# A change to a kernel

A Trainium2 kernel in raw Bass. Each change is traced through the code before it is run; then its result is given, and at the end why.

## The inputs

From the reference program:

~~~python
D_MODEL = 1024
BATCH = 1
SEQ = 1024
DEPTH = 1
CTX_LEN = 256
GRID_W = 64
POOL_WIDTH = D_MODEL
POOL_GROUPS = 4
POOL_GROUP_DIM = POOL_WIDTH // POOL_GROUPS
POOL_WINDOWS = (2, 4, 8, 16)
N_HEADS = 16
QK_NOPE = 128
QK_ROPE = 64
V_DIM = 128
Q_LORA = 256
KV_LORA = 128
MLA_WIDTH = N_HEADS * V_DIM
ROPE_THETA = 10000.0
Q_BLOCK = 128
NORM_EPS = 1e-6
IN_SPLITS = (POOL_WIDTH, POOL_WIDTH, Q_LORA, KV_LORA + QK_ROPE, MLA_WIDTH, D_MODEL, D_MODEL)
IN_WIDTH = sum(IN_SPLITS)
kernel_name = "hybrid_pool_mla_prefix_dit_block"
_drawn_inputs = setup_inputs
def setup_inputs(seed: int = 0) -> dict:
    key = jax.random.key(seed)
    ks = jax.random.split(key, 20)
    f32 = jnp.float32
    n = lambda k, shape, s: jax.random.normal(k, shape, f32) * s
    return {
        "x": n(ks[0], (BATCH, SEQ, D_MODEL), 1.0),
        "c": n(ks[1], (BATCH, D_MODEL), 1.0),
        "ctx": n(ks[2], (BATCH, CTX_LEN, D_MODEL), 1.0),
        "c_ctx": n(ks[3], (D_MODEL,), 1.0),
        "ada_w": n(ks[4], (DEPTH, D_MODEL, 3 * D_MODEL), D_MODEL ** -0.5),
        "ada_b": n(ks[5], (DEPTH, 3 * D_MODEL), 0.02),
        "norm_g": 1.0 + n(ks[6], (DEPTH, D_MODEL), 0.05),
        "w_in": n(ks[7], (DEPTH, D_MODEL, IN_WIDTH), D_MODEL ** -0.5),
        "b_gate": n(ks[8], (DEPTH, 2 * D_MODEL), 0.02),
        "w_pool": n(ks[9], (DEPTH, POOL_GROUPS, POOL_GROUP_DIM, POOL_GROUP_DIM), POOL_GROUP_DIM ** -0.5),
        "pool_scale": 1.0 + n(ks[10], (DEPTH, POOL_WIDTH), 0.1),
        "q_norm_g": 1.0 + n(ks[11], (DEPTH, Q_LORA), 0.05),
        "w_qb": n(ks[12], (DEPTH, Q_LORA, N_HEADS * (QK_NOPE + QK_ROPE)), Q_LORA ** -0.5),
        "kv_norm_g": 1.0 + n(ks[13], (DEPTH, KV_LORA), 0.05),
        "w_kvb": n(ks[14], (DEPTH, KV_LORA, N_HEADS * (QK_NOPE + V_DIM)), KV_LORA ** -0.5),
        "w_proj_pool": n(ks[15], (DEPTH, POOL_WIDTH, D_MODEL), POOL_WIDTH ** -0.5),
        "w_proj_mla": n(ks[16], (DEPTH, MLA_WIDTH, D_MODEL), MLA_WIDTH ** -0.5),
        "w_out": n(ks[17], (DEPTH, D_MODEL, D_MODEL), D_MODEL ** -0.5),
        "final_g": 1.0 + n(ks[18], (D_MODEL,), 0.05),
    }
def setup_inputs(seed=0):
    import zlib
    import numpy as np
    out = dict(_drawn_inputs(seed))
    spreads = {}
    factors = {'ctx': 8.0,
     'ada_b': 4.093,
     'norm_g': 2.679,
     'b_gate': 8.0,
     'q_norm_g': 8.0,
     'kv_norm_g': 8.0}
    for name, (base, spread) in spreads.items():
        noise = np.random.default_rng([zlib.crc32(name.encode()), seed]).standard_normal(out[name].shape)
        drawn = base * np.exp(spread * noise) if base else spread * noise
        out[name] = __import__('jax').numpy.asarray(drawn.astype(out[name].dtype))
    for name, factor in factors.items():
        out[name] = (out[name] * factor).astype(out[name].dtype)
    return out
~~~

## The kernel

This version passes the check below. Parts that the changes do not touch are left out, as marked.

~~~python
from contextlib import ExitStack
import concourse.bass as bass
from concourse import mybir
F32 = mybir.dt.float32
F32R = mybir.dt.float32r
BF16 = mybir.dt.bfloat16
ACT = mybir.ActivationFunctionType
ALU = mybir.AluOpType
AX_X = mybir.AxisListType.X
P = 128
D = 1024
KT = D // P
SEQ = 1024
CTX = 256
XT = SEQ // P
CT = CTX // P
KEYS = SEQ + CTX
NKT = KEYS // P
HALF = 512
NHALF = SEQ // HALF
QT = HALF // P
HEADS = 16
PAIRS = HEADS // 2
NOPE = 128
ROPE = 64
RH = ROPE // 2
VD = 128
QL = 256
QLT = QL // P
KVL = 128
LORA = QL + KVL + ROPE
MLA = HEADS * VD
WINDOWS = (2, 4, 8, 16)
GROUPS = len(WINDOWS)
PAD = max(WINDOWS) // 2
UW = SEQ + 2 * PAD
EPS = 1e-6
SCALE = float(NOPE + ROPE) ** -0.5
O_U = 0
O_GP = O_U + D
O_QA = O_GP + D
O_KV = O_QA + QL
O_GM = O_KV + KVL + ROPE
O_MP = O_GM + MLA
O_MM = O_MP + D
R_ADAB, R_NG, R_BG, R_PS, R_QG, R_C, R_CC, R_END = 0, 24, 32, 48, 56, 58, 66, 74
class Chip:
    pass
def mm3(nc, out, ah, al, bh, bl, first, last):
    nc.tensor.matmul(out, ah, bh, start=first, stop=False)
    nc.tensor.matmul(out, ah, bl, start=False, stop=False)
    return nc.tensor.matmul(out, al, bh, start=False, stop=last)
def loaded_as(nc, ctx, raw_name, name, shape):
# ... lines 54 to 59 stand in the diff
    nc.gpsimd.wait_ge(k.wH_rdy, n + 1)
    nc.gpsimd.tensor_tensor(k.wL[:, slot, :], k.wst[:, slot, :], k.wH[:, slot, :].bitcast(F32),
                            ALU.subtract).then_inc(k.wL_rdy, 1)
def stage_tokens(nc, k):
    GT = [(0, QT), (QT, QT), (XT, CT)]
    NG = len(GT)
    XB = 3
    XS = 6
    AS = 4
    assert XT + CT - XS == GT[0][1]
    with ExitStack() as ctx:
        def sb(name, shape, dt=F32):
            return ctx.enter_context(nc.sbuf_tensor(name, shape, dt))
        def sem(name):
            return ctx.enter_context(nc.semaphore(name))
        with ExitStack() as place:
            k.wH, k.wL = (place.enter_context(nc.sbuf_tensor(n, [P, 2, D], F32R)) for n in ("wH", "wL"))
        xs = sb("xs", [P, XS, D])
        vecs = sb("vecs", [R_END, P])
        junk = sb("junk", [P, D], BF16)
        wlH = sb("wlH", [P, KT, LORA], F32R)
        wl_raw, wlL = loaded_as(nc, ctx, "wl_raw", "wlL", [P, KT, LORA])
        vec4, hcH = loaded_as(nc, ctx, "vec4", "hcH", [P, KT, CTX])
        hcL = sb("hcL", [P, KT, CTX], F32R)
        htmp = sb("htmp", [P, 2, HALF])
        kcos = sb("kcos", [P, XT, RH])
        ksin = sb("ksin", [P, XT, RH])
        kvg = sb("kvg", [P, KVL])
        condT = sb("condT", [P, 2 * KT])
        cond = k.cond
        cond4 = sb("cond4", [P, KT, 4], F32R)
        modp = sb("modp", [P, 2 * KT, 2])
        mod = sb("mod", [P, 2 * KT, 2])
        gain = sb("gain", [P, KT, 2])
        ssq = sb("ssq", [P, XT + CT])
        rst = sb("rst", [P, XT + CT])
        rstd = sb("rstd", [P, XT + CT])
        lms = sb("lms", [P, XT + CT, 2])
        lsd = sb("lsd", [P, XT + CT, 2])
        lrs = sb("lrs", [P, XT + CT, 2])
        qn = sb("qn", [P, 2, QL])
        cn = sb("cn", [P, 2, KVL])
        rp1 = sb("rp1", [P, 2, ROPE])
        rp2 = sb("rp2", [P, 2, ROPE])
        kr = sb("kr", [P, 2, ROPE])
        krH = sb("krH", [P, 2, 2, ROPE], F32R)
# ... lines 106 to 113 stand in the diff
        ps_v = pb("ps_v")
        ps_x.append(ps_v)
        ps_row = [ps_p[0], ps_p[1], ps_t, ps_u]
        vec_in = sem("vec_in")
        tab_in = sem("tab_in")
        ada_in = [sem(f"ada_in{j}") for j in range(AS)]
        x_in = [sem(f"x_in{j}") for j in range(XS)]
        wl_in = sem("wl_in")
        vt_ps = sem("vt_ps")
        vt_rdy = sem("vt_rdy")
        th_rdy = sem("th_rdy")
        cond_rdy = sem("cond_rdy")
        ada_used = sem("ada_used")
        cond4H_rdy = sem("cond4H_rdy")
        cond4_rdy = sem("cond4_rdy")
        adaH_rdy = sem("adaH_rdy")
        adaL_rdy = sem("adaL_rdy")
        row_act = sem("row_act")
        row_dve = sem("row_dve")
        ada_ps = sem("ada_ps")
        modp_rdy = sem("modp_rdy")
        mod_rdy = sem("mod_rdy")
        gain_rdy = sem("gain_rdy")
        ssq_rdy = sem("ssq_rdy")
        rst_rdy = sem("rst_rdy")
        rstd_rdy = sem("rstd_rdy")
        xn_rdy = sem("xn_rdy")
        x_ps = sem("x_ps")
        hH_rdy = sem("hH_rdy")
        ht_rdy = sem("ht_rdy")
        hL_rdy = sem("hL_rdy")
        wlH_rdy = sem("wlH_rdy")
        wlL_rdy = sem("wlL_rdy")
        p_ps = sem("p_ps")
        lms_rdy = sem("lms_rdy")
        lsd_rdy = sem("lsd_rdy")
        lrs_rdy = sem("lrs_rdy")
        rope_step = sem("rope_step")
        lat_rdy = sem("lat_rdy")
        latH_rdy = sem("latH_rdy")
        latL_rdy = sem("latL_rdy")
        t_ps = sem("t_ps")
        tH_rdy = sem("tH_rdy")
        tL_rdy = sem("tL_rdy")
        block = ctx.enter_context(nc.Block())
        def x_tile(t):
            return k.x[t * P:(t + 1) * P, :] if t < XT else k.ctx[(t - XT) * P:(t - XT + 1) * P, :]
        def hslice(g, ft):
            t0, n = GT[g]
            if t0 < XT:
                return k.hH[:, ft, t0 * P:(t0 + n) * P], k.hL[:, ft, t0 * P:(t0 + n) * P], n * P
            return hcH[:, ft, :], hcL[:, ft, :], n * P
        def ada_slot(t, kt):
            s = kt % AS
            return t[:, 2 * s:2 * s + 2, :].rearrange("p a b -> p (a b)")
        @block.sync
        def _(sp):
# ... lines 171 to 204 left out
        def _(act):
            def ada_hi(kt):
                act.wait_ge(ada_in[kt % AS], 16 * (kt // AS + 1))
                nc.scalar.activation(ada_slot(k.hH, kt), ada_slot(k.h_raw, kt), ACT.Copy).then_inc(adaH_rdy, 1)
# ... lines 209 to 224 left out
            def modulate(g):
# ... lines 226 to 228 left out
                for ft in range(KT):
                    act.wait_ge(x_ps, KT * g + ft + 1)
                    hi, _, n = hslice(g, ft)
                    j = int(g == NG - 1)
                    nc.scalar.activation(hi, ps_x[(KT * g + ft) % XB][:, 0:n], ACT.Identity, scale=gain[:, ft, j:j + 1],
# ... lines 234 to 236 left out
            def latent_stats(t):
                act.wait_ge(p_ps, t + 1)
                ps = ps_p[t % 2]
# ... lines 240 to 261 left out
            def latent_T_hi(t):
                act.wait_ge(t_ps, t + 1)
                c = slice(t * P, (t + 1) * P)
# ... lines 265 to 303 left out
        def _(dve):
            nc.vector.memset(k.eps[:], EPS)
            dve.wait_ge(vt_ps, 1)
            nc.vector.tensor_copy(k.vt[:, 0:R_END], ps_v[:, 0:R_END]).then_inc(vt_rdy, 1)
# ... lines 308 to 325 left out
            def modulate(g):
                for ft in range(KT):
# ... lines 328 to 333 left out
                    j = int(g == NG - 1)
                    nc.vector.tensor_scalar(htmp[:, ft % 2, 0:n], ps_x[i % XB][:, 0:n], gain[:, ft, j:j + 1],
                                            mod[:, ft, j:j + 1], ALU.mult, ALU.add).then_inc(ht_rdy, 1)
# ... lines 337 to 340 left out
            def latents(t):
                s = t % 2
                a = 0 if t < XT else 1
                ps = ps_p[s]
# ... lines 345 to 379 left out
            def latents_T_lo(t):
                c = slice(t * P, (t + 1) * P)
# ... lines 382 to 390 left out
            for kt in range(KT):
# ... lines 392 to 394 left out
                nc.vector.tensor_tensor(ada_slot(k.hL, kt), ada_slot(k.h_raw, kt), ada_slot(k.hH, kt).bitcast(F32),
# ... lines 396 to 429 left out
        def _(pool):
            def modulated_lo(g):
                for ft in range(KT):
                    i = KT * g + ft
                    pool.wait_ge(ht_rdy, i + 1)
# ... lines 435 to 437 left out
            for g in range(NG):
                modulated_lo(g)
            pool.wait_ge(x_ps, NG * KT)
# ... lines 441 to 443 left out
        def _(pe):
            pe.wait_ge(vec_in, 16 * 8)
            nc.tensor.transpose(ps_v[:, 0:R_END], vecs[:], k.ident[0:R_END, 0:R_END]).then_inc(vt_ps, 1)
            pe.wait_ge(cond4_rdy, 1)
            for kt in range(KT):
                pe.wait_ge(adaL_rdy, kt + 1)
                for c in range(4):
                    cc = slice(c * HALF, (c + 1) * HALF)
                    nc.tensor.matmul(ps_row[c][0:4, :], cond4[:, kt, :], ada_slot(k.hH, kt)[:, cc], start=(kt == 0),
                                     stop=False)
                    last = nc.tensor.matmul(ps_row[c][0:4, :], cond4[:, kt, :], ada_slot(k.hL, kt)[:, cc],
                                            start=False, stop=(kt == KT - 1))
                last.then_inc(ada_used, 1)
            def transposes(g, ft):
                t0, n = GT[g]
                if ft == 0:
                    pe.wait_ge(xn_rdy, t0 + n)
                i = KT * g + ft
                if i >= XB:
                    pe.wait_ge(ht_rdy, i - XB + 1)
                for t in range(t0, t0 + n):
                    last = nc.tensor.transpose(ps_x[i % XB][:, (t - t0) * P:(t - t0 + 1) * P],
                                               xs[:, t % XS, ft * P:(ft + 1) * P], k.ident[:])
                last.then_inc(x_ps, 1)
            def project(t, g=None):
                w = LORA if t < XT else LORA - QL
                hi, lo = (k.hH, k.hL) if t < XT else (hcH, hcL)
                c = slice(t * P, (t + 1) * P) if t < XT else slice((t - XT) * P, (t - XT + 1) * P)
                if t >= 2:
                    pe.wait_ge(lat_rdy, t - 1)
                for kt in range(KT):
                    if t == 0:
                        pe.wait_ge(wlL_rdy, kt + 1)
                        pe.wait_ge(hL_rdy, kt + 1)
                    last = mm3(nc, ps_p[t % 2][:, 0:w], hi[:, kt, c], lo[:, kt, c], wlH[:, kt, LORA - w:],
                               wlL[:, kt, LORA - w:], kt == 0, kt == KT - 1)
                    if kt == KT - 1:
                        last.then_inc(p_ps, 1)
                    if g is not None:
                        transposes(g, kt)
            def turn(t):
                s = t % 2
                pe.wait_ge(latL_rdy, t + 1)
                if t:
                    pe.wait_ge(tL_rdy, t)
                if t < XT:
                    for i in range(QLT):
                        nc.tensor.transpose(ps_t[:, i * P:(i + 1) * P], qn[:, s, i * P:(i + 1) * P], k.ident[:])
                nc.tensor.transpose(ps_t[:, 2 * P:3 * P], cn[:, s, :], k.ident[:])
                nc.tensor.transpose(ps_t[:, 3 * P:4 * P], krH[:, s, :, :].rearrange("p a b -> p (a b)").bitcast(F32),
                                    k.ident[:])
                nc.tensor.transpose(ps_u[:, 0:P], krL[:, s, :, :].rearrange("p a b -> p (a b)").bitcast(F32),
                                    k.ident[:]).then_inc(t_ps, 1)
            for ft in range(XB):
                transposes(0, ft)
            pe.wait_ge(row_act, 1)
            pe.wait_ge(row_dve, 1)
            for o in range(2 * KT):
                last = nc.tensor.transpose(ps_ada[:, 4 * o:4 * o + 4],
                                           vec4[0:4, :, :].rearrange("p a b -> p (a b)")[:, o * P:(o + 1) * P],
                                           k.ident[0:4, 0:4])
            last.then_inc(ada_ps, 1)
            for ft in range(XB, KT):
                transposes(0, ft)
            for t in range(XT + CT):
                if t == QT:
                    pe.wait_ge(hL_rdy, 2 * KT)
                if t == XT:
                    pe.wait_ge(hL_rdy, 3 * KT)
# ... lines 513 to 518 stand in the diff
                      k.w_qb[:, bass.ds(h * (NOPE + ROPE), NOPE + ROPE)].rearrange("(a p) n -> p a n", p=P)
                      ).then_inc(k.wq_in[slot], 16)
    nc.sync.dma_start(k.wkv_st[:, slot, :], k.w_kvb[:, bass.ds(h * (NOPE + VD), NOPE + VD)]
                      ).then_inc(k.wq_in[slot], 16)
def load_rope(nc, k, half):
    c = slice(half * HALF, (half + 1) * HALF)
    nc.sync.dma_start(k.cs[:, 0, :], k.qcos_d[:, c]).then_inc(k.cs_in, 16)
    nc.sync.dma_start(k.cs[:, 1, :], k.qsin_d[:, c]).then_inc(k.cs_in, 16)
def stage_gates(nc, k):
    G_PER = HEADS // GROUPS
    G0 = KT
    GP0 = G0 + GROUPS * (G_PER + 1)
    MM0, MP0, PA0 = GP0 + KT, GP0 + 2 * KT, GP0 + 3 * KT
    UNITS = PA0 + KT
    GM = 2 * KT
    G_USES = 2 * G_PER + 4
    GPM = GM + GROUPS * G_USES
    MMM = GPM + 2 * KT
    GPH = KT + GROUPS * (G_PER + 3)
    assert UNITS % 2 == 0 and GM % 4 == 0 and G_USES % 4 == 0
    with ExitStack() as ctx:
        def sb(name, shape, dt=F32):
            return ctx.enter_context(nc.sbuf_tensor(name, shape, dt))
        def sem(name):
            return ctx.enter_context(nc.semaphore(name))
        wst, w_in = k.wst, k.w_in_sem
        wH, wL = k.wH, k.wL
        for name in ("wH", "wL"):
            sb(name + "_place", [P, 2, D])
        with ExitStack() as place:
            for name, shape in (("wq_st", [P, 2, QLT, NOPE + ROPE]), ("wkv_st", [P, 2, NOPE + VD]), ("cs", [P, 2, HALF])):
                k.__dict__[name] = place.enter_context(nc.sbuf_tensor(name, shape, F32))
        pA = sb("pA", [P, UW])
        pB = sb("pB", [P, UW])
        inv = sb("inv", [P, SEQ])
        up = sb("up", [P, KT, UW])
        dH = sb("dH", [P, 2, SEQ], F32R)
        dL = sb("dL", [P, 2, SEQ], F32R)
# ... lines 557 to 567 stand in the diff
        ones_rdy = sem("ones_rdy")
        gate_in = [sem("gate_in0"), sem("gate_in1")]
        gate_sum = sem("gate_sum")
        gate_ps = sem("gate_ps")
        gate_rdy = sem("gate_rdy")
        th_rdy = sem("th_rdy2")
        stored = k.stored
        inv_in = sem("inv_in")
        win = sem("win")
        d_rdy = sem("d_rdy")
        dH_rdy = sem("dH_rdy")
        dL_rdy = sem("dL_rdy")
        zp_rdy = sem("zp_rdy")
        zpH_rdy = sem("zpH_rdy")
        zpL_rdy = sem("zpL_rdy")
        thp_in = [sem("thp_in0"), sem("thp_in1")]
        block = ctx.enter_context(nc.Block())
        def w_cols(c0):
            return k.w_in[:, bass.ds(c0, P)].rearrange("(a p) n -> p a n", p=P)
        @block.sync
        def _(sp):
            def load(slot, src):
                sp.dma_start(wst[:, slot, :].rearrange("p (a n) -> p a n", a=KT), src).then_inc(w_in[slot], 16)
            with sp.Fori(1, KT // 2) as i:
                for b in range(2):
                    sp.wait_ge(wL_rdy, 2 * i + (b - 1))
                    load(b, w_cols((2 * i + b) * P + O_U))
            for g in range(GROUPS):
                if g:
                    sp.wait_ge(d_rdy, 2 * g)
                sp.dma_start(inv[:], k.pool_inv[g:g + 1, :].to_broadcast([P, SEQ])).then_inc(inv_in, 16)
                n = G0 + (G_PER + 1) * g
                with sp.Fori(0, G_PER // 2) as i:
                    for b in range(2):
                        sp.wait_ge(wL_rdy, 2 * i + (n + b - 1))
                        load((n + b) % 2, w_cols((2 * i + (G_PER * g + b)) * P + O_GM))
                n += G_PER
                sp.wait_ge(wL_rdy, n - 1)
                sp.dma_start(wst[:, n % 2, 0:2 * 2 * P].rearrange("p (a n) -> p a n", a=2),
                             k.w_pool[g].rearrange("(a p) n -> p a n", p=P)).then_inc(w_in[n % 2], 16)
            def pair(i, n0, off):
                for b in range(2):
                    sp.wait_ge(wL_rdy, 2 * i + (n0 + b - 1))
                    load(b, w_cols((2 * i + b) * P + off))
            for n0, off in ((GP0, O_GP), (MM0, O_MM)):
                with sp.Fori(0, KT // 2) as i:
                    pair(i, n0, off)
            sp.wait_ge(dL_rdy, KT)
            for kt in range(2):
                sp.dma_start((pA, pB)[kt][:, 0:D], k.ada_w[kt * P:(kt + 1) * P, 2 * D:3 * D]).then_inc(gate_in[kt], 16)
            with sp.Fori(0, KT // 2 - 1) as i:
                pair(i, MP0, O_MP)
# ... lines 620 to 631 left out
            for b in range(2):
                sp.wait_ge(wL_rdy, PA0 + b - 1)
# ... lines 634 to 636 left out
            with sp.Fori(0, KT // 2 - 1) as i:
                for b in range(2):
                    pool_tanh(i, b)
                    sp.wait_ge(wL_rdy, 2 * i + (PA0 + b + 1))
# ... lines 641 to 648 left out
        def _(pool):
            nc.gpsimd.memset(up[:, :, 0:PAD], 0.0)
            nc.gpsimd.memset(up[:, :, PAD + SEQ:UW], 0.0).then_inc(pads, 1)
            for n in range(2, UNITS):
                pool.wait_ge(used, n - 1)
                split_weights(nc, k, n % 2, n)
        @block.scalar
        def _(act):
            for g in range(GROUPS):
                for q in range(G_PER):
                    for h in range(2):
                        m = GM + G_USES * g + 2 * q + h
                        act.wait_ge((half_ps, used)[h], (KT + (G_PER + 3) * g, G0 + (G_PER + 1) * g)[h] + q + 1)
                        if g or q:
                            act.wait_ge(ev_dve, m - 1 if q else m - 5)
                        nc.scalar.activation(th[:, h, :], bank[m % 4][:], ACT.Tanh, scale=0.5).then_inc(th_rdy, 1)
# ... lines 665 to 667 left out
                    if q in (1, 2):
                        j = 2 * g + q - 1
                        act.wait_ge(d_rdy, j + 1)
                        if g:
                            act.wait_ge(used, G0 + (G_PER + 1) * g)
                        nc.scalar.activation(dH[:, q - 1, :], (pA if g % 2 else pB)[:, 0:SEQ], ACT.Copy
                                             ).then_inc(dH_rdy, 1)
            with act.Fori(0, KT // 2) as i:
                for b in range(2):
                    for h in range(2):
                        act.wait_ge((half_ps, used)[h], 2 * i + ((GPH, GP0)[h] + b + 1))
                        act.wait_ge(ev_dve, 4 * i + (GPM + 2 * b + h - 1))
                        nc.scalar.activation(th[:, h, :], bank[2 * b + h][:], ACT.Tanh, scale=0.5).then_inc(th_rdy, 1)
            act.wait_ge(zp_rdy, 2 * KT)
            for seg, (dst, bg) in enumerate(((k.th_d, KT), (k.thp_d, 0))):
                for j in range(KT):
                    for h in range(2):
                        r = seg * 2 * KT + 2 * j + h
                        act.wait_ge((half_ps, used)[h], (GPH, GP0)[h] + (seg + 1) * KT + j + 1)
                        act.wait_ge(stored[h], 16 * (HEADS + seg * KT + j))
                        nc.scalar.activation(ob[:, h, :], bank[r % 4][:], ACT.Tanh, scale=0.5,
# ... lines 689 to 691 left out
            act.wait_ge(used, PA0)
            for kt in range(KT):
                nc.scalar.activation(k.hH[:, kt, :], up[:, kt, PAD:PAD + SEQ], ACT.Copy).then_inc(zpH_rdy, 1)
# ... lines 695 to 701 left out
        def _(dve):
            nc.vector.memset(ones[:], 1.0).then_inc(ones_rdy, 1)
            dve.wait_ge(pads, 1)
            with dve.Fori(0, KT // 2) as i:
                for b in range(2):
                    for h in range(2):
                        dve.wait_ge((half_ps, used)[h], 2 * i + (b + 1))
                        nc.vector.tensor_copy(up[:, bass.ds(2 * i + b, 1), PAD + h * HALF:PAD + (h + 1) * HALF],
                                              bank[2 * b + h][:].unsqueeze(1)).then_inc(ev_dve, 1)
# ... lines 711 to 736 left out
            for g in range(GROUPS):
                for q in range(G_PER):
                    for h in range(2):
# ... lines 740 to 744 left out
                        nc.vector.scalar_tensor_tensor(out=ob[:, h, :], in0=th[:, h, :], scalar=1.0,
                                                       in1=bank[m % 4][:], op0=ALU.add, op1=ALU.mult
# ... lines 747 to 756 left out
                        pool_tile(g, 2 * g + q)
                for dt in range(2):
                    for h in range(2):
                        m = GM + G_USES * g + 2 * G_PER + 2 * dt + h
                        dve.wait_ge(*((used, G0 + (G_PER + 1) * (g + 1)) if dt and h else
                                      (half_ps, KT + (G_PER + 3) * g + G_PER + 2 * dt + h + 1)))
                        nc.vector.tensor_scalar(up[:, 2 * g + dt, PAD + h * HALF:PAD + (h + 1) * HALF], bank[m % 4][:],
                                                k.vt[:, R_PS + 2 * g + dt:R_PS + 2 * g + dt + 1], None,
                                                ALU.mult).then_inc(ev_dve, 1)
            for h in range(2):
                dve.wait_ge(stored[h], 16 * HEADS)
            with dve.Fori(0, KT // 2) as i:
                for b in range(2):
                    for h in range(2):
                        a = 2 * b + h
                        dve.wait_ge(th_rdy, 4 * i + (2 * HEADS + a + 1))
                        nc.vector.scalar_tensor_tensor(out=ob[:, h, :], in0=th[:, h, :], scalar=1.0,
                                                       in1=bank[a][:], op0=ALU.add, op1=ALU.mult).then_inc(ev_dve, 1)
                        dve.wait_ge(ev_dve, 4 * i + (GPM + a + 1))
                        t = up[:, bass.ds(2 * i + b, 1), PAD + h * HALF:PAD + (h + 1) * HALF]
                        nc.vector.scalar_tensor_tensor(out=t, in0=t, scalar=0.5, in1=ob[:, h, :].unsqueeze(1),
                                                       op0=ALU.mult, op1=ALU.mult).then_inc(zp_rdy, 1)
            for kt in range(KT):
                dve.wait_ge(gate_in[kt % 2], 16 * (kt // 2 + 1))
                row, c = (pA, pB)[kt % 2][:, 0:D], k.cond[:, kt, 0:1]
                if kt:
                    dve.wait_ge(gate_sum, kt)
                    nc.vector.scalar_tensor_tensor(out=inv[:], in0=row, scalar=c, in1=inv[:], op0=ALU.mult,
                                                   op1=ALU.add).then_inc(gate_sum, 1)
                else:
                    nc.vector.tensor_scalar(inv[:], row, c, None, ALU.mult).then_inc(gate_sum, 1)
            for kt in range(KT):
                dve.wait_ge(zpH_rdy, kt + 1)
                nc.vector.tensor_tensor(k.hL[:, kt, :], up[:, kt, PAD:PAD + SEQ], k.hH[:, kt, :].bitcast(F32),
                                        ALU.subtract).then_inc(zpL_rdy, 1)
            dve.wait_ge(gate_ps, 1)
            nc.vector.scalar_tensor_tensor(out=k.gateT[:], in0=ps_gate[:],
                                           scalar=0.5, in1=k.vt[:, R_ADAB + 2 * KT:R_ADAB + 3 * KT],
                                           op0=ALU.mult, op1=ALU.add).then_inc(gate_rdy, 1)
            with dve.Fori(0, KT // 2) as i:
                for b in range(2):
                    for h in range(2):
                        a = 2 * b + h
                        dve.wait_ge((half_ps, used)[h], 2 * i + ((GPH, GP0)[h] + 3 * KT + b + 1))
                        dve.wait_ge(thp_in[h], 32 * i + 16 * (b + 1))
                        dve.wait_ge(stored[h], 32 * i + 16 * (HEADS + 2 * KT + b))
                        nc.vector.scalar_tensor_tensor(out=ob[:, h, :], in0=th[:, h, :], scalar=1.0,
                                                       in1=bank[a][:], op0=ALU.add, op1=ALU.mult).then_inc(ev_dve, 1)
        @block.tensor
        def _(pe):
            def unit(slot, n, b0, free=None, free_at=0):
                pe.wait_ge(wL_rdy, n + 1)
# ... lines 809 to 826 stand in the diff
                with pe.Fori(0, G_PER // 2) as i:
                    for b in range(2):
                        unit((n + b) % 2, 2 * i + (n + b), 2 * b, ev_dve, 4 * i + (m + 2 * b - 3))
                n, m = n + G_PER, m + 2 * G_PER
                pe.wait_ge(wL_rdy, n + 1)
                pe.wait_ge(dL_rdy, 2 * g + 2)
                for dt in range(2):
                    for h in range(2):
                        pe.wait_ge(ev_dve, m + 2 * dt + h - 3)
                        for kt in range(2):
                            w = slice(kt * 2 * P + dt * P, kt * 2 * P + (dt + 1) * P)
                            c = slice(h * HALF, (h + 1) * HALF)
                            last = mm3(nc, bank[2 * dt + h][:], wH[:, n % 2, w], wL[:, n % 2, w], dH[:, kt, c],
                                       dL[:, kt, c], kt == 0, kt == 1)
                        last.then_inc(used if dt and h else half_ps, 1)
            units(GP0, ev_dve, GPM - 3)
            pe.wait_ge(ev_dve, MMM)
            for b in range(2):
                unit(b, MM0 + b, 2 * b)
            units(MM0, ev_act, -3, first=1)
            units(MP0, ev_act, 2 * KT - 3)
            pe.wait_ge(ev_act, 4 * KT)
            pe.wait_ge(ones_rdy, 1)
            pe.wait_ge(gate_sum, KT)
            for o in range(KT):
                last = nc.tensor.matmul(ps_gate[:, o:o + 1], inv[:, o * P:(o + 1) * P], ones[:], start=True, stop=True)
            last.then_inc(gate_ps, 1)
            pe.wait_ge(wL_rdy, PA0 + 1)
            for kt in range(KT):
                pe.wait_ge(zpL_rdy, kt + 1)
                for h in range(2):
                    w, c = slice(kt * P, (kt + 1) * P), slice(h * HALF, (h + 1) * HALF)
                    last = mm3(nc, bank[h][:], wH[:, 0, w], wL[:, 0, w], k.hH[:, kt, c], k.hL[:, kt, c],
                               kt == 0, kt == KT - 1)
                    if kt == KT - 1:
                        last.then_inc((half_ps, used)[h], 1)
            unit(1, PA0 + 1, 2)
            units(PA0, ev_dve, MMM - 3, first=1)
QCHUNKS = ((0, 512), (512, 1024), (1024, KEYS))
QKT = (((0, 1, 2), (3, 4), (5, 6), (7, 8, 9)),
       ((0, 1, 2), (3, 4, 5), (6, 7), (8, 9)),
       ((0, 1, 2), (3, 4, 5), (6, 7), (8, 9)),
       ((0, 1), (2, 3), (4, 5, 6), (7, 8, 9)))
M_PRO = 4
TAIL = ("R", "o", "y0", "y1", "y2", "y3", "y4", "R last", "y5", "o last", "y6", "y7",
        "h0", "h1", "h2", "h3", "h4", "h5", "h6", "h7")
def unit_products(j, kind):
    y = kind != "first"
    last = kind == "last"
    prev = ["R", "o"] * (y or j > 1)
    if j == 0:
        return [["rope"], prev, ["turn", "q"], ["absorb"]]
# ... lines 879 to 904 left out
def stage_attention(nc, k):
# ... lines 906 to 908 left out
    with ExitStack() as ctx:
        def sb(name, shape, dt=F32):
            return ctx.enter_context(nc.sbuf_tensor(name, shape, dt))
        def sem(name):
            return ctx.enter_context(nc.semaphore(name))
        with ExitStack() as place:
            k.wo_raw, k.woL = loaded_as(nc, place, "wo_raw", "woL", [P, KT, D])
            k.woH = place.enter_context(nc.sbuf_tensor("woH", [P, KT, D], F32R))
# ... lines 917 to 946 left out
        ps_s = ctx.enter_context(nc.psum_tensor("ps_s", [P, 3 * 512], F32))
        ps_pt = [ctx.enter_context(nc.psum_tensor(f"ps_pt{b}", [P, HALF], F32)) for b in range(2)]
        ps_o = ctx.enter_context(nc.psum_tensor("ps_o", [P, HALF], F32))
        ps_m = [ctx.enter_context(nc.psum_tensor(f"ps_m{b}", [P, HALF], F32)) for b in range(2)]
# ... lines 951 to 984 left out
        block = ctx.enter_context(nc.Block())
# ... lines 986 to 1011 left out
        def _(sp):
# ... lines 1013 to 1053 left out
            for b in range(2):
                f = slice(b * KT // 2, (b + 1) * KT // 2)
# ... lines 1056 to 1125 left out
        def _(act):
# ... lines 1127 to 1152 left out
            def rope_hi(r, half):
                act.wait_ge(tq_rdy, r + 1)
                c = slice(half * HALF, (half + 1) * HALF)
# ... lines 1156 to 1252 left out
        def _(dve):
            def lo(out, x, hi):
                return nc.vector.tensor_tensor(out, x, hi.bitcast(F32), ALU.subtract)
            def small(name, at, b, half=0, slot=0, hi=None, unit=None):
# ... lines 1257 to 1265 left out
                elif name == "R":
                    dve.wait_ge(m_ps, at + 1)
                    dve.wait_ge(sg_in, 16 * (unit + 1))
# ... lines 1269 to 1283 left out
            def rope_lo(r, half):
                dve.wait_ge(q2H_rdy, r + 1)
                c = slice(half * HALF, (half + 1) * HALF)
# ... lines 1287 to 1291 left out
            def maximum(u, j, qt, c):
                n = 4 * u + qt
                dve.wait_ge(s_chunk[c], n + 1)
                last = nc.vector.tensor_reduce(mx[:, j % 2, qt, c:c + 1], ps_s[:, slice(*QCHUNKS[c])], AX_X, ALU.max)
# ... lines 1296 to 1311 left out
            def body(i, kind):
                for j in range(4):
# ... lines 1314 to 1317 left out
                    def filler(name):
# ... lines 1319 to 1324 left out
                        small(name, at, b, half=(j + 1) % 2, slot=(j // 2 + 1) % 2, hi=hi, unit=w)
# ... lines 1326 to 1358 left out
            def tail(n):
                name = TAIL[n].split()[0]
                small(name, TAIL0 + n, (TAIL0 + n) % 2, unit=v if "last" in TAIL[n] else v - 1)
                if name[0] in "yh":
                    if name in ("y0", f"y{KT // 2}"):
                        dve.wait_ge(th_in_sem[int(name != "y0")], 16)
                    c = slice((name[0] == "h") * HALF, ((name[0] == "h") + 1) * HALF)
# ... lines 1366 to 1382 left out
        def _(pe):
            def small(name, at, b, half=0, slot=0, unit=None, ju=None):
# ... lines 1385 to 1391 left out
                elif name == "absorb":
                    for kt in range(QLT):
                        w = slice(kt * P, (kt + 1) * P)
                        last = mm3(nc, ps[:, w], opH[:, w], opL[:, w], opH[:, 2 * P:3 * P], opL[:, 2 * P:3 * P],
                                   True, True)
                elif name == "q":
                    for kt in range(QLT):
                        w = slice(kt * P, (kt + 1) * P)
                        c = slice(half * HALF, (half + 1) * HALF)
                        last = mm3(nc, ps[:], wcH[:, slot, w], wcL[:, slot, w], k.qnH[:, kt, c], k.qnL[:, kt, c],
                                   kt == 0, kt == QLT - 1)
                elif name == "rope":
                    for kt in range(QLT):
                        c = slice(half * HALF, (half + 1) * HALF)
                        last = mm3(nc, ps[:], wrH[:, kt, :, :].rearrange("p a b -> p (a b)"),
                                   wrL[:, kt, :, :].rearrange("p a b -> p (a b)"), k.qnH[:, kt, c], k.qnL[:, kt, c],
                                   kt == 0, kt == QLT - 1)
                elif name == "R":
                    pe.wait_ge(rinv_rdy, unit + 1)
# ... lines 1411 to 1413 left out
                elif name == "o":
                    pe.wait_ge(opL_rdy, unit + 1)
                    last = mm3(nc, ps[:], wvH[:, slot, :], wvL[:, slot, :], opH[:], opL[:], True, True)
                else:
                    y_half = int(name[0] == "h")
                    w = slice(int(name[1]) * P, (int(name[1]) + 1) * P)
                    for hp in range(2):
                        last = mm3(nc, ps[:], wpH[:, hp, w], wpL[:, hp, w], zH[:, hp, y_half, :], zL[:, hp, y_half, :],
                                   hp == 0, hp == 1)
                last.then_inc(m_ps, 1)
            def scores(j, qt, c):
                half, hp = j % 2, j // 2
                lo_, hi_ = QCHUNKS[c]
                t = slice(qt * P, (qt + 1) * P)
                t2 = slice(half * HALF + qt * P, half * HALF + (qt + 1) * P)
                kc = slice(lo_, hi_)
# ... lines 1430 to 1443 left out
            def values(v, kt):
# ... lines 1445 to 1447 left out
                mm3(nc, ps_o[:], k.ctokH[:, kt, :], k.ctokL[:, kt, :], ptH[:, kt % 2, :], ptL[:, kt % 2, :],
# ... lines 1449 to 1457 left out
            def body(i, kind):
                for j in range(4):
# ... lines 1460 to 1465 left out
                    def filler(name):
# ... lines 1467 to 1481 left out
                        elif name == "o":
                            pe.wait_ge(wvL_rdy, 2 * i + j // 2)
                            small(name, a, b, slot=(j // 2 + 1) % 2, unit=w)
                        elif name == "R":
                            small(name, a, b, unit=w, ju=j)
# ... lines 1487 to 1527 left out
            def tail(n):
                last = "last" in TAIL[n]
                small(TAIL[n].split()[0], TAIL0 + n, (TAIL0 + n) % 2, slot=1, unit=v if last else v - 1,
# ... lines 1531 to 1548 left out
def stage_output(nc, k):
    with ExitStack() as ctx:
        def sb(name, shape, dt=F32):
            return ctx.enter_context(nc.sbuf_tensor(name, shape, dt))
        def sem(name):
            return ctx.enter_context(nc.semaphore(name))
# ... lines 1555 to 1563 left out
        yp_in, yL = loaded_as(nc, ctx, "yp_in", "yL", [P, KT, SEQ])
        xr.append(sb("xr1", [P, D]))
        res = sb("res", [P, 2, D])
        fsq = sb("fsq", [P, XT, 3])
        ps_r = [ctx.enter_context(nc.psum_tensor(f"ps_r{b}", [P, HALF], F32)) for b in range(8)]
        ps_g = ps_r[6:8]
# ... lines 1570 to 1587 left out
        block = ctx.enter_context(nc.Block())
# ... lines 1589 to 1633 left out
        def _(dve):
# ... lines 1635 to 1641 left out
            for h in range(2):
                dve.wait_ge(gt_ps, h + 1)
                nc.vector.tensor_scalar(gate[:, h * HALF:(h + 1) * HALF], ps_g[h][:], 0.5, None, ALU.mult
                                        ).then_inc(gt_rdy, 1)
            dve.wait_ge(gt_rdy, 2)
            for t in range(XT):
                if t >= 2:
                    dve.wait_ge(out_done[t % 2], 16 * (t // 2))
                for h in range(2):
                    dve.wait_ge(r_ps, 2 * t + h + 1)
                    c = slice(h * HALF, (h + 1) * HALF)
# ... lines 1653 to 1667 left out
        def _(pe):
            for h in range(2):
                for f in range(QT):
                    ft = h * QT + f
                    last = nc.tensor.transpose(ps_g[h][:, f * P:(f + 1) * P],
                                               k.gateT[:, ft:ft + 1].to_broadcast([P, P]), k.ident[:])
                last.then_inc(gt_ps, 1)
            def product(n, kt):
                ts, c = slice(n // 2 * P, (n // 2 + 1) * P), slice(n % 2 * HALF, (n % 2 + 1) * HALF)
                return mm3(nc, ps_r[n % 8][:], yH[:, kt, ts], yL[:, kt, ts], woH[:, kt, c], woL[:, kt, c],
                           kt == 0, kt == KT - 1)
            for kt in range(KT):
                pe.wait_ge(yL_rdy, kt + 1)
                pe.wait_ge(woL_rdy, kt + 1)
                for n in range(6):
                    last = product(n, kt)
                    if kt == KT - 1:
                        last.then_inc(r_ps, 1)
            for n in range(6, 2 * XT):
                if n == 6:
                    pe.wait_ge(gt_rdy, 2)
                if n >= 8:
                    pe.wait_ge(r_read, n - 7)
                for kt in range(KT):
                    last = product(n, kt)
                last.then_inc(r_ps, 1)
def build_program(nc, k):
    with ExitStack() as ctx:
        def sb(name, shape, dt=F32):
            return ctx.enter_context(nc.sbuf_tensor(name, shape, dt))
        k.ident = sb("ident", [P, P])
        k.vt = sb("vt", [P, R_END])
        k.eps = sb("eps", [P, 1])
        k.qgs = sb("qgs", [P, QLT])
        k.bgh = sb("bgh", [P, 2 * KT])
        k.gateT = sb("gateT", [P, KT])
        k.cond = sb("cond", [P, KT, 2])
        k.woH_rdy, k.woL_rdy, k.yH_rdy = (ctx.enter_context(nc.semaphore(n)) for n in ("woH_rdy", "woL_rdy", "yH_rdy"))
        k.stored = [ctx.enter_context(nc.semaphore(f"stored{h}")) for h in range(2)]
        k.wq_in = [ctx.enter_context(nc.semaphore(f"wq_in{b}")) for b in range(2)]
        k.cs_in = ctx.enter_context(nc.semaphore("cs_in"))
        k.wo_in_sem = ctx.enter_context(nc.semaphore("wo_in_sem"))
        with ExitStack() as place:
            k.th_in, k.yH = loaded_as(nc, place, "th_in", "yH", [P, KT, SEQ])
        with ExitStack() as latents:
            def lat(name, shape, dt=F32R):
                return latents.enter_context(nc.sbuf_tensor(name, shape, dt))
            k.qnH = lat("qnH", [P, QLT, SEQ])
            k.qnL = lat("qnL", [P, QLT, SEQ])
            k.cH = lat("cH", [P, KEYS])
            k.cL = lat("cL", [P, KEYS])
            k.k2H = lat("k2H", [P, KEYS])
            k.k2L = lat("k2L", [P, KEYS])
            k.ctokH = lat("ctokH", [P, NKT, KVL])
            k.ctokL = lat("ctokL", [P, NKT, KVL])
            with ExitStack() as early:
                k.hH = early.enter_context(nc.sbuf_tensor("hH", [P, KT, SEQ], F32R))
                k.h_raw, k.hL = loaded_as(nc, early, "h_raw", "hL", [P, KT, SEQ])
# ... lines 1726 to 1731 stand in the diff
            stage_attention(nc, k)
        stage_output(nc, k)
def rope_tables():
    import numpy as np
    half = ROPE // 2
    inv = (1.0 / (np.float32(10000.0) ** (np.arange(0, half, 2, dtype=np.float32) / np.float32(half)))).astype(np.float32)
    t = np.arange(SEQ)
    ang = np.concatenate([(t // 64).astype(np.float32)[:, None] * inv, (t % 64).astype(np.float32)[:, None] * inv], axis=1)
    cos, sin = np.cos(ang).astype(np.float32), np.sin(ang).astype(np.float32)
    q_cos = np.tile(cos.T, (P // RH, 1))
    q_sin = np.concatenate([-sin.T, sin.T] * (P // ROPE), axis=0)
    return cos, sin, np.ascontiguousarray(q_cos), np.ascontiguousarray(q_sin)
def pool_counts():
    import numpy as np
    t = np.arange(SEQ)
    rows = [1.0 / (np.clip(t + w // 2, 0, SEQ) - np.clip(t - w // 2, 0, SEQ)).astype(np.float32) for w in WINDOWS]
    return np.stack(rows).astype(np.float32)
def kernel(x, c, ctx, c_ctx, ada_w, ada_b, norm_g, w_in, b_gate, w_pool, pool_scale, q_norm_g, w_qb,
           kv_norm_g, w_kvb, w_proj_pool, w_proj_mla, w_out, final_g):
    import numpy as np
    import concourse.bacc as bacc
    from concourse.bass_utils import run_bass_kernel_spmd
    nc = bacc.Bacc("TRN2", target_bir_lowering=False, num_devices=1)
    cos, sin, q_cos, q_sin = rope_tables()
    arrays = {
        "x": np.asarray(x).reshape(SEQ, D), "ctx": np.asarray(ctx).reshape(CTX, D),
        "c": np.asarray(c).reshape(KT, P), "c_ctx": np.asarray(c_ctx).reshape(KT, P),
        "ada_w": np.asarray(ada_w)[0], "ada_b": np.asarray(ada_b).reshape(3 * KT, P),
        "norm_g": np.asarray(norm_g).reshape(KT, P), "w_in": np.asarray(w_in)[0],
        "b_gate": np.asarray(b_gate).reshape(2 * KT, P), "w_pool": np.asarray(w_pool)[0],
        "pool_scale": np.asarray(pool_scale).reshape(KT, P), "q_norm_g": np.asarray(q_norm_g).reshape(QLT, P),
        "w_qb": np.asarray(w_qb)[0], "kv_norm_g": np.asarray(kv_norm_g).reshape(1, KVL),
        "w_kvb": np.asarray(w_kvb)[0], "w_proj_pool": np.asarray(w_proj_pool)[0],
        "w_proj_mla": np.asarray(w_proj_mla)[0], "w_out": np.asarray(w_out)[0],
        "final_g": np.asarray(final_g).reshape(1, D),
        "ident_d": np.eye(P, dtype=np.float32), "kcos_d": cos, "ksin_d": sin, "qcos_d": q_cos, "qsin_d": q_sin,
        "pool_inv": pool_counts(),
    }
    arrays = {n: np.ascontiguousarray(a) for n, a in arrays.items()}
    k = Chip()
    for n, a in arrays.items():
        k.__dict__[n] = nc.dram_tensor("in_" + n, a.shape, F32, kind="ExternalInput").ap()
    k.out = nc.dram_tensor("out", (SEQ, D), F32, kind="ExternalOutput").ap()
    k.sg_d = nc.dram_tensor("sg_scratch", (HEADS, P, SEQ), F32, kind="Internal").ap()
    k.yp_d = nc.dram_tensor("yp_scratch", (KT, P, SEQ), F32, kind="Internal").ap()
    k.thp_d = nc.dram_tensor("thp_scratch", (KT, P, SEQ), F32, kind="Internal").ap()
    k.th_d = nc.dram_tensor("th_scratch", (KT, P, SEQ), F32, kind="Internal").ap()
    build_program(nc, k)
    result = run_bass_kernel_spmd(nc, [{"in_" + n: a for n, a in arrays.items()}], core_ids=[0]).results[0]["out"]
    return result.reshape(1, SEQ, D)
~~~

## The check

Each version is built for the chip and then run in the instruction-level simulator with its race detector on. The run must end, and the outputs must be finite and agree with the reference within bounds. A version can fail by a data race, a semaphore race, a deadlock, NaN or inf, wrong values, a read of memory that it has not written, or a refusal by the build. The simulator fills memory that was never written with NaN and refuses most reads of bytes that still belong to an earlier tile.

## Change 1, to the kernel above

~~~diff
--- before.py
+++ after.py
@@ -54,6 +54,13 @@
     with nc.sbuf_tensor(raw_name, shape, F32) as raw:
         pass
     return raw, ctx.enter_context(nc.sbuf_tensor(name, shape, F32R))
+def unit_half(nc, k, out, slot, h):
+    c = slice(h * HALF, (h + 1) * HALF)
+    for kt in range(KT):
+        w = slice(kt * P, (kt + 1) * P)
+        last = mm3(nc, out[:], k.wH[:, slot, w], k.wL[:, slot, w], k.hH[:, kt, c], k.hL[:, kt, c], kt == 0,
+                   kt == KT - 1)
+    return last
 def split_weights(nc, k, slot, n):
     nc.gpsimd.wait_ge(k.w_in_sem[slot], (n - slot) * 8 + 16)
     nc.gpsimd.tensor_copy(k.wH[:, slot, :], k.wst[:, slot, :]).then_inc(k.wH_rdy, 1)
@@ -106,13 +113,12 @@
         krL = sb("krL", [P, 2, 2, ROPE], F32R)
         def pb(name):
             return ctx.enter_context(nc.psum_tensor(name, [P, 512], F32))
+        ps_x, ps_p = k.bank[0:2], k.bank[2:4]
         ps_ada = pb("ps_ada")
-        ps_x = [pb("ps_x0"), pb("ps_x1")]
-        ps_p = [pb("ps_p0"), pb("ps_p1")]
         ps_t = pb("ps_t")
         ps_u = pb("ps_u")
         ps_v = pb("ps_v")
-        ps_x.append(ps_v)
+        ps_x = ps_x + [ps_v]
         ps_row = [ps_p[0], ps_p[1], ps_t, ps_u]
         vec_in = sem("vec_in")
         tab_in = sem("tab_in")
@@ -513,6 +519,10 @@
                 project(t, {2: 1, 5: 2}.get(t))
                 if t:
                     turn(t - 1)
+            pe.wait_ge(ht_rdy, NG * KT)
+            pe.wait_ge(k.wL_rdy, 1)
+            for h in range(2):
+                unit_half(nc, k, ps_x[h], 0, h).then_inc((k.half_ps, k.used)[h], 1)
             turn(XT + CT - 1)
 def load_head(nc, k, h, slot):
     nc.sync.dma_start(k.wq_st[:, slot, :, :],
@@ -557,11 +567,11 @@
         th = sb("th", [P, 2, HALF])
         ob = sb("ob", [P, 2, HALF])
         ones = sb("ones", [P, 1])
+        bank = k.bank
         ps_gate = ctx.enter_context(nc.psum_tensor("ps_gate", [P, KT], F32))
-        bank = [ctx.enter_context(nc.psum_tensor(f"ps_g{i}", [P, HALF], F32)) for i in range(4)]
         wL_rdy = k.wL_rdy
-        used = sem("w_used")
-        half_ps = sem("half_ps")
+        used = k.used
+        half_ps = k.half_ps
         ev_dve = sem("ev_dve")
         ev_act = sem("ev_act")
         pads = sem("pads")
@@ -809,18 +819,12 @@
                 for h in range(2):
                     if free is not None:
                         pe.wait_ge(free, free_at + h)
-                    c = slice(h * HALF, (h + 1) * HALF)
-                    for kt in range(KT):
-                        w = slice(kt * P, (kt + 1) * P)
-                        last = mm3(nc, bank[b0 + h][:], wH[:, slot, w], wL[:, slot, w], k.hH[:, kt, c], k.hL[:, kt, c],
-                                   kt == 0, kt == KT - 1)
-                    last.then_inc((half_ps, used)[h], 1)
+                    unit_half(nc, k, bank[b0 + h], slot, h).then_inc((half_ps, used)[h], 1)
             def units(n0, free, free_at, first=0):
                 with pe.Fori(first, KT // 2) as i:
                     for b in range(2):
                         unit(b, 2 * i + (n0 + b), 2 * b, free, 4 * i + (free_at + 2 * b))
-            for n in range(2):
-                unit(n, n, 2 * n)
+            unit(1, 1, 2)
             units(0, ev_dve, -3, first=1)
             for g in range(GROUPS):
                 n, m = G0 + (G_PER + 1) * g, GM + G_USES * g
@@ -1726,6 +1730,8 @@
                 k.wst = early.enter_context(nc.sbuf_tensor("wst", [P, 2, D], F32))
                 k.w_in_sem = [early.enter_context(nc.semaphore(f"w_in{b}")) for b in range(2)]
                 k.wH_rdy, k.wL_rdy = (early.enter_context(nc.semaphore(n)) for n in ("wH_rdy2", "wL_rdy2"))
+                k.half_ps, k.used = (early.enter_context(nc.semaphore(n)) for n in ("half_ps", "w_used"))
+                k.bank = [early.enter_context(nc.psum_tensor(f"bank{b}", [P, HALF], F32)) for b in range(4)]
                 stage_tokens(nc, k)
                 stage_gates(nc, k)
             k.yacc = ctx.enter_context(nc.sbuf_tensor("yacc", [P, KT, SEQ], F32, side="right"))
~~~

### Trace

1. Hunks in order.
- `unit_half` is added: for one half `h` it runs KT = 8 `mm3` groups from `k.wH/k.wL[:, slot, w]` and `k.hH/k.hL[:, kt, c]` into `out[:]`, returning the last matmul.
- In `stage_tokens`, `ps_x` and `ps_p` become `k.bank[0:2]` and `k.bank[2:4]`; `ps_ada` is now allocated after them; `ps_x = ps_x + [ps_v]` replaces the append.
- On the PE, before `turn(XT + CT - 1)`: waits on `ht_rdy` at 24 and `k.wL_rdy` at 1, then two `unit_half` calls into `ps_x[0]`, `ps_x[1]`, incrementing `k.half_ps` and `k.used`.
- In `stage_gates`, `bank`, `used`, `half_ps` become the shared objects.
- `unit` calls `unit_half`; `for n in range(2): unit(n, n, 2 * n)` becomes `unit(1, 1, 2)`.
- `build_program` creates the two semaphores and four banks in `early`.

2. PSUM space. In `stage_tokens` the tensors are four `bank`, then `ps_ada`, `ps_t`, `ps_u`, `ps_v`: 8 tensors of [P, 512] F32, 2 KiB each, 16 KiB per partition. The old list also had eight. In `stage_gates` the four banks plus `ps_gate` fit; the banks now start at offset 0, and each coincides with one physical bank. `stage_attention` needs 3 + 2 + 1 + 2 = 8 banks; its call is indented outside `with ExitStack() as early`, so the four are returned first. The space closes.

3. List handling. `k.bank[0:2]` is a new list, and `ps_x + [ps_v]` builds another, so `k.bank` keeps four entries. Closures such as `transposes` read `ps_x` when called, after the reassignment, and `% XB` with XB = 3 finds three entries. `ps_row` takes `ps_p[0], ps_p[1]`, now banks 2 and 3.

4. Are banks 0 and 1 free when unit 0 writes them? Transposes run i = 0..23. Bank 0 takes i = 21, bank 1 takes i = 22, `ps_v` takes i = 23. The vector engine's `tensor_scalar(htmp..., ps_x[i % XB]...)` increments `ht_rdy` once per i, so `ht_rdy >= 24` puts all its reads behind. The scalar engine also reads these banks: `activation(hi, ps_x[...], ACT.Identity, ...)`. Whether `ht_rdy` covers that depends partly on omitted lines 328 to 333. hL = htmp − hi needs `hi` finished, an order that the passing kernel above must already have, and the PE has already waited `pe.wait_ge(hL_rdy, 3 * KT)` at t == XT, before this code. A completed lo part for each i stands behind a finished hi part, so both readers of banks 0 and 1 are done. The reuse wait in `transposes` takes the same `ht_rdy` edge.

5. Are the moving operands complete? Unit 0 reads `k.hH/k.hL[:, kt, 0:512]` and `[512:1024]`, groups 0 and 1. `hL_rdy >= 16` was waited at t == QT and 24 at t == XT. Group 2 goes to `hcH, hcL`. The aliased `h_raw` bytes were consumed by the ada phase before, and `project` already reads the same hL. No later write of hH or hL by token-stage compute shows in the printed lines.

6. Are the weights there, under the right name? `k.wH, k.wL` are allocated and released, so `xs` (6 × 4 KiB) covers their 16 KiB. The pool writes them only after `pool.wait_ge(x_ps, NG * KT)`, when every transpose has read `xs`. Lines 441 to 443 are omitted, but gates starts the pool at `range(2, UNITS)` while its PE waits `wL_rdy` at n + 1 for unit 1, so splits 0 and 1 belong to the token stage. `split_weights` writes `wH` slot 0, then `wL` slot 0 with `.then_inc(k.wL_rdy, 1)` after waiting `wH_rdy`; `wL_rdy >= 1` therefore covers both. The concurrent split 1 touches slot 1 only. The bytes were last written through wH/wL, so no stale `xs` data is read.

7. Can the new waits deadlock? `ht_rdy` 24 already precedes `hL_rdy` 24, which the PE has passed. For `wL_rdy`, the pool needs `modulated_lo` for all groups, then `x_ps` 24; all transposes were issued by `project(5, 2)`. It also needs the `wst` load, whose issuing lines are omitted; `wst` is its own allocation in `early` and its data does not depend on the last `turn`. `latents(9)` needs `p_ps` 10, incremented in `project(9)` before the new code; `turn(9)` waits `latL_rdy` 10 and `tL_rdy` 9, fed by work already issued. No printed edge runs from `turn(9)` back to the pool.

8. Neighbours on the PE. `turn(9)` writes `ps_t` and `ps_u`, separate banks from 0 and 1, while the scalar and vector engines read `ps_t`, `ps_u` or `ps_p`. Would `first_mm` at kt == 0 disturb another group? The Trainium skill's PSUM page confines the clear to the bank and quadrants written, and banks 0 and 1 each have one group open. The next two `mm3` products accumulate onto set bits.

9. Semaphore counts. Unit 0 adds one to `half_ps` (h = 0) and one to `used` (h = 1), as the removed `unit(0, 0, 0)` did. In gates, the vector engine at i = 0, b = 0 waits `half_ps >= 1`, then `used >= 1`, and reads bank 0, bank 1: exactly the ones filled. Unit 1 waits `wL_rdy >= 2` and raises both to 2, filling banks 2 and 3, which `ps_p` users left before the block ended. `units(0, ev_dve, -3, first=1)` at i = 1, b = 0 waits `ev_dve` 1 then 2, so bank 0 is overwritten only after its copy. Later bases (GPH, GP0, PA0) keep their totals.

10. Do early increments let something run ahead? The pool's n = 2 waits `used >= 1` and rewrites slot 0; that wait is met on entry. `used` rides on the last matmul of half 1, and the Trainium skill's TensorE page states matmuls start and finish in program order, so both halves have read slot 0. The load into `wst` slot 0 still waits `wL_rdy` 1, which means split 0 has read it. Increments come from the PE alone, in order.

11. Removed block. The old unit 0 carried one wait, `pe.wait_ge(wL_rdy, 1)`, with `free=None`; it reappears in the token stage. Operand shapes are unchanged: F32R [P, 128] stationary, [P, 512] moving, one F32 bank out. Two extra semaphores during the token stage leave it below the 256 on the core, of which some are reserved.

12. Weighing. No fault follows from the printed lines. The riskiest access is unit 0 writing `ps_x[0]` and `ps_x[1]` after the modulation reads, closed by `pe.wait_ge(ht_rdy, NG * KT)` together with the earlier `hL_rdy` 3 * KT; the aliased weight read is closed by `pe.wait_ge(k.wL_rdy, 1)`. The residual doubt is in omitted pool and sync lines. The forecast is a pass.

Verdict before the run: it passes the check (chance of passing: 90 in 100).

### Result

The version passed the check.

## Why change 1 passed

A near version read memory that it had not written, or went out of bounds:

~~~text
RuntimeError: Attempt to read data for psum tensor ps_g0 (id: 9) accessed memory that's potentially conflicting with
  - ps_x0 (line 115, 
~~~

From that version to this one:

~~~diff
--- before.py
+++ after.py
@@ -114,11 +114,10 @@
         def pb(name):
             return ctx.enter_context(nc.psum_tensor(name, [P, 512], F32))
-        ps_x = [pb("ps_x0"), pb("ps_x1")]
+        ps_x, ps_p = k.bank[0:2], k.bank[2:4]
         ps_ada = pb("ps_ada")
-        ps_p = [pb("ps_p0"), pb("ps_p1")]
         ps_t = pb("ps_t")
         ps_u = pb("ps_u")
         ps_v = pb("ps_v")
-        ps_x.append(ps_v)
+        ps_x = ps_x + [ps_v]
         ps_row = [ps_p[0], ps_p[1], ps_t, ps_u]
         vec_in = sem("vec_in")
@@ -569,5 +568,5 @@
         ob = sb("ob", [P, 2, HALF])
         ones = sb("ones", [P, 1])
-        bank = [ctx.enter_context(nc.psum_tensor(f"ps_g{i}", [P, HALF], F32)) for i in range(4)]
+        bank = k.bank
         ps_gate = ctx.enter_context(nc.psum_tensor("ps_gate", [P, KT], F32))
         wL_rdy = k.wL_rdy
@@ -1733,4 +1732,5 @@
                 k.wH_rdy, k.wL_rdy = (early.enter_context(nc.semaphore(n)) for n in ("wH_rdy2", "wL_rdy2"))
                 k.half_ps, k.used = (early.enter_context(nc.semaphore(n)) for n in ("half_ps", "w_used"))
+                k.bank = [early.enter_context(nc.psum_tensor(f"bank{b}", [P, HALF], F32)) for b in range(4)]
                 stage_tokens(nc, k)
                 stage_gates(nc, k)
~~~

Unit 0's product now crosses a stage border: `stage_tokens` fills banks that the vector engine reads in `stage_gates` with `nc.vector.tensor_copy(up[...], bank[2 * b + h][:]...)`. It could break most easily over which tensor owns those bytes.

The near version wrote `ps_x[0]` as `ps_x0`, a tensor of the token stage, and read a newly allocated `ps_g{i}`. The message names exactly that pair: a read of `ps_g0` conflicting with `ps_x0`. The deciding rule comes from the message and the stated check: the simulator refuses most reads, through another tensor, of bytes still belonging to an earlier tile, and it refused this one.

The passing version allocates `k.bank` in `early`, which spans both stages. `ps_x, ps_p = k.bank[0:2], k.bank[2:4]` and `bank = k.bank` make writer and reader one tensor, so there is no second owner.

The order also holds. `pe.wait_ge(ht_rdy, NG * KT)`, after the earlier `hL_rdy` 24, puts unit 0 behind the modulation readers of banks 0 and 1. `half_ps` and `used` each reach 1 on the last matmul of their half, and the gate-stage copies wait on those values.

Whether the near version would go wrong on a chip was not run; the refusal concerns ownership.

The trace in hindsight. The forecast was right. Step 9 comes nearest to deciding it: "reads bank 0, bank 1: exactly the ones filled". It checks bank and count, but not that writer and reader are one tensor held open by `early`, which is what the near version lacked. Step 1 records the shared objects without weighing them, and step 12 ranks another access as riskiest.



Steps 4, 6 and 7 leaned partly on left-out lines: the waits in `modulate`, the Pool calls that split units 0 and 1, and the `wst` load. The pass settles in the simulator that the new waits end and that the weights are there; it settles nothing about the chip.

To carry over. When a product is moved to an earlier stage than its reader, check that both use one PSUM tensor whose allocation spans both stages; equal bank addresses under two names do not satisfy this simulator.
